# A change to a kernel

A Trainium2 kernel in raw Bass. Each change is traced through the code before it is run; then its result is given, and at the end why.

## The inputs

From the reference program:

~~~python
D_MODEL = 1024
BATCH = 1
SEQ = 256
DEPTH = 2
N_A_LAYERS = DEPTH // 2
N_B_LAYERS = DEPTH - N_A_LAYERS
A_HEADS = 16
A_HEAD_DIM = D_MODEL // A_HEADS
MOBA_BLOCK = 256
MOBA_TOPK = 3
MOBA_QCHUNK = 64
B_HEADS = 8
B_HEAD_DIM = D_MODEL // (2 * B_HEADS)
B_QBLOCK = 128
D_FF = 128 * (-(-8 * D_MODEL // (3 * 128)))
CONV_WIDTH = 3
ROPE_THETA = 500000.0
ROPE_FRACTION = 4
LN_EPS = 1e-5
SUBLN_EPS = 1e-5
DEEPNORM_ALPHA = (2 * DEPTH) ** 0.25
DEEPNORM_BETA = (8 * DEPTH) ** -0.25
kernel_name = "yoco_moba_diffattn_convffn_deepnorm"
_drawn_inputs = setup_inputs
def setup_inputs(seed: int = 0) -> dict:
    key = jax.random.key(seed)
    ks = jax.random.split(key, 16)
    D = D_MODEL
    f32 = jnp.float32
    nrm = lambda k, shape, s: jax.random.normal(k, shape, f32) * s
    x = jax.random.normal(ks[0], (BATCH, SEQ, D), f32)
    offsets = jax.random.randint(ks[1], (BATCH, 1), 0, 1024, dtype=jnp.int32)
    positions = offsets + jnp.arange(SEQ, dtype=jnp.int32)[None, :]
    qkv_scale = jnp.concatenate([jnp.ones((2 * D,), f32), jnp.full((D,), DEEPNORM_BETA, f32)])
    a_w_qkv = nrm(ks[2], (N_A_LAYERS, D, 3 * D), D ** -0.5) * qkv_scale
    a_w_o = nrm(ks[3], (N_A_LAYERS, D, D), D ** -0.5 * DEEPNORM_BETA)
    kv_scale = jnp.concatenate([jnp.ones((D,), f32), jnp.full((D,), DEEPNORM_BETA, f32)])
    w_kv_shared = nrm(ks[4], (D, 2 * D), D ** -0.5) * kv_scale
    b_w_q = nrm(ks[5], (N_B_LAYERS, D, D), D ** -0.5)
    b_w_o = nrm(ks[6], (N_B_LAYERS, D, D), D ** -0.5 * DEEPNORM_BETA)
    b_lambda = nrm(ks[7], (N_B_LAYERS, 4, B_HEAD_DIM), 0.1)
    b_subln_g = 1.0 + nrm(ks[8], (N_B_LAYERS, 2 * B_HEAD_DIM), 0.02)
    ln_g = 1.0 + nrm(ks[9], (DEPTH, 2, D), 0.02)
    ln_b = nrm(ks[10], (DEPTH, 2, D), 0.02)
    ffn_w_in = nrm(ks[11], (DEPTH, D, 2 * D_FF), D ** -0.5)
    ffn_conv_w = nrm(ks[12], (DEPTH, CONV_WIDTH, D_FF), CONV_WIDTH ** -0.5)
    ffn_conv_b = nrm(ks[13], (DEPTH, D_FF), 0.01)
    ffn_w_out = nrm(ks[14], (DEPTH, D_FF, D), D_FF ** -0.5 * DEEPNORM_BETA)
    return {"x": x, "positions": positions, "a_w_qkv": a_w_qkv, "a_w_o": a_w_o,
            "w_kv_shared": w_kv_shared, "b_w_q": b_w_q, "b_w_o": b_w_o,
            "b_lambda": b_lambda, "b_subln_g": b_subln_g, "ln_g": ln_g, "ln_b": ln_b,
            "ffn_w_in": ffn_w_in, "ffn_conv_w": ffn_conv_w, "ffn_conv_b": ffn_conv_b,
            "ffn_w_out": ffn_w_out}
def setup_inputs(seed=0):
    import zlib
    import numpy as np
    out = dict(_drawn_inputs(seed))
    spreads = {}
    factors = {'b_subln_g': 23.923, 'ffn_conv_b': 8.0}
    for name, (base, spread) in spreads.items():
        noise = np.random.default_rng([zlib.crc32(name.encode()), seed]).standard_normal(out[name].shape)
        drawn = base * np.exp(spread * noise) if base else spread * noise
        out[name] = __import__('jax').numpy.asarray(drawn.astype(out[name].dtype))
    for name, factor in factors.items():
        out[name] = (out[name] * factor).astype(out[name].dtype)
    return out
~~~

## The kernel

This version passes the check below. Parts that the changes do not touch are left out, as marked.

~~~python
import math
from contextlib import ExitStack
import concourse.bass as bass
import numpy as np
from concourse import mybir
F32 = mybir.dt.float32
F32R = mybir.dt.float32r
I32 = mybir.dt.int32
ALU = mybir.AluOpType
ACT = mybir.ActivationFunctionType
AX = mybir.AxisListType
# ... lines 12 to 17 stand in the diff
TWO_PI = 2.0 * math.pi
ROUND = 1.5 * 2.0 ** 23
def two_pi_pieces():
    rest, pieces = TWO_PI, []
# ... lines 22 to 27 left out
STEPS = {
# ... lines 29 to 39 left out
    "pv": ("PE", 0.7),
    "square": ("ACT", 0.7),
    "mean": ("DVE", 0.15),
    "subln": ("DVE", 0.5),
# ... lines 44 to 50 stand in the diff
TURN_FILLS = ("qkT", "probT", "outT")
HOP = 0.12
PATIENCE = {"split_hi": 4.0, "split_lo": 4.0, "drain": 1.0, "rope": 2.0}
def mixer_schedule(layer, first_chunk):
    A = layer == 0
    after = {}
# ... lines 57 to 67 stand in the diff
        c = chunk(*step[1:3]) if step[0] == "proj" else first_chunk + 12 + step[1] // 2
        uses[c] = step
    pair = lambda m: m // 2 if A else m
    for c in range(first_chunk + RING, first_chunk + 17):
        for half in range(2):
# ... lines 73 to 81 left out
    for cg in range(6):
        after[("drain", cg)] = [("proj", cg, 7, 1)]
        if cg + 2 < 6:
            after[("proj", cg + 2, 0, 0)].append(("drain", cg))
        if cg % 3 < 2:
            after[("rope", cg)] = [("drain", cg)]
            for f in range(2):
                after[("qkT", cg, f)] = [("rope", cg)]
# ... lines 90 to 96 stand in the diff
        add(("mask", m), ("scores", m), ("exp", m - 2))
        if m >= 2:
            after[("scores", m)].append(("mask", m - 2))
        add(("exp", m), ("mask", m), ("probT", m - 4 if A else m // 2 - 2))
        k = m if A else m // 2
        if A or m % 2:
# ... lines 103 to 105 left out
            add(("pv", k), ("probT_out", k), ("drain", 3 * g + 2), ("out_lo", pair(k) - 1) if A else ("subln", k - 1))
            if not A:
# ... lines 108 to 110 left out
                add(("outT", k), ("subln", k))
            if not A or m % 2:
                add(("out_hi", pair(k)), ("pv", k) if A else ("outT", k))
# ... lines 114 to 120 stand in the diff
    for kind, steps in kinds.items():
        if kind not in ("proj", "wo"):
            steps.sort()
    order = {"PE": [], "ACT": [], "DVE": []}
    free = dict.fromkeys(order, 0.0)
# ... lines 126 to 144 left out
        for kind, steps in waiting.items():
# ... lines 146 to 157 left out
        engine, takes = STEPS[step[0]]
# ... lines 159 to 161 left out
        free[engine] = end[step] = start + takes
# ... lines 163 to 165 left out
        elif step[0] in ("qkT_out", "probT_out") or not A and step[0] == "out_lo":
            turn_bank_free = end[step]
    return order
def yoco_trunk(nc, x, positions, a_w_qkv, a_w_o, w_kv_shared, b_w_q, b_w_o, b_lambda, b_subln_g,
               ln_g, ln_b, ffn_w_in, ffn_conv_w, ffn_conv_b, ffn_w_out, out):
    SEQ, D = x.shape[1], x.shape[2]
    LAYERS = ln_g.shape[0]
    DFF = ffn_w_out.shape[1]
    ST, KT = SEQ // P, D // P
    FT = DFF // P
    GROUPS = FT // 2
    HALF = D // 2
    ALPHA = (2 * LAYERS) ** 0.25
# ... lines 179 to 182 left out
    QKV_CHUNKS, WO_CHUNKS = 12, 4
    LAYER_CHUNKS = QKV_CHUNKS + WO_CHUNKS + 3 * GROUPS
    CHUNKS = LAYERS * LAYER_CHUNKS
    MAPS = 16
# ... lines 187 to 189 left out
    fill_of = {fill: n for n, fill in enumerate(fills)}
    def ffn_chunk(layer, i, which):
        base = layer * LAYER_CHUNKS + QKV_CHUNKS + WO_CHUNKS
# ... lines 193 to 198 stand in the diff
        def sem(name):
            return ctx.enter_context(nc.semaphore(name))
        raw = [sb(f"raw{s}", [P, CHUNK]) for s in range(RING)]
        w_hi = [sb(f"w_hi{s}", [P, CHUNK], F32R) for s in range(RING)]
        w_lo = [sb(f"w_lo{s}", [P, CHUNK], F32R) for s in range(RING)]
        xs = sb("xs", [P, ST, D])
# ... lines 205 to 210 stand in the diff
        oT_lo = sb("oT_lo", [P, KT, SEQ], F32R)
        masked = sb("masked", [P, 2, 3 * P])
        probs = sb("probs", [P, 4, 3 * P])
# ... lines 214 to 221 left out
        conv = sb("conv", [P, 2, SEQ])
        gelu = sb("gelu", [P, 2, SEQ])
        hidden = sb("hidden", [P, 2, SEQ])
        hT_hi = [sb(f"hT_hi{b}", [P, 2, SEQ], F32R) for b in range(2)]
        hT_lo = [sb(f"hT_lo{b}", [P, 2, SEQ], F32R) for b in range(2)]
# ... lines 227 to 230 left out
        stats = sb("stats", [P, ST, 2, 6])
# ... lines 232 to 235 left out
        ident = sb("ident", [P, P])
        causal = sb("causal", [P, 3 * P])
        zeros = sb("zeros", [P, 4 * P], F32R)
# ... lines 239 to 260 left out
        wide = [bank(f"wide{b}") for b in range(4)]
# ... lines 262 to 265 left out
        up_bank, gate_bank = side[0:2], side[2:4]
        raw_in = [sem(f"raw_in{s}") for s in range(RING)]
        hi_done, lo_done, chunk_used = sem("hi_done"), sem("lo_done"), sem("chunk_used")
# ... lines 269 to 271 left out
        angle_done, sines_done, lam_dot_done, lam_exp_done = (
            sem("angle_done"), sem("sines_done"), sem("lam_dot_done"), sem("lam_exp_done"))
        pool_step, act_step, dve_step = sem("pool_step"), sem("act_step"), sem("dve_step")
        xT_filled, xhi_done, xlo_done = sem("xT_filled"), sem("xhi_done"), sem("xlo_done")
        cols_filled, cols_drained = sem("cols_filled"), sem("cols_drained")
        proj_drained, rope_done = sem("proj_drained"), sem("rope_done")
        turn_filled, turn_drained = sem("turn_filled"), sem("turn_drained")
        scores_done, max_done, exp_done, norm_done = (
            sem("scores_done"), sem("max_done"), sem("exp_done"), sem("norm_done"))
# ... lines 281 to 288 stand in the diff
        @block.sync
        def _(sp):
            def load_x(st):
                sp.dma_start(xs[:, st, :], x[0, st * P:(st + 1) * P, :]).then_inc(x_in[st], 16)
            load_x(0)
            def load(c, slot, dst, src):
                if not isinstance(c, int) or c >= RING:
                    sp.wait_ge(lo_done, c - RING + 1)
                sp.dma_start(dst(raw[slot][:, :]), src).then_inc(raw_in[slot], 16)
            for layer in range(LAYERS):
                base = layer * LAYER_CHUNKS
                for cg in range(6):
                    g, mat = divmod(cg, 3)
                    if layer == 0:
                        w, col = a_w_qkv[0], mat * D + g * HALF
                    else:
# ... lines 305 to 313 stand in the diff
                    c = base + QKV_CHUNKS + t
                    load(c, c % RING, lambda r: r.rearrange("p (k n) -> p k n", k=2),
                         wo[2 * P * t:2 * P * (t + 1), :].rearrange("(k p) n -> p k n", p=P))
# ... lines 317 to 339 left out
        def _(pool):
# ... lines 341 to 367 left out
            for n in range(2 * LAYERS):
                if n % 2 == 0:
                    if n:
                        pool.wait_ge(norm_x_done, 4 * n)
# ... lines 372 to 374 left out
                if n == 2:
                    for p in range(MAPS // 2):
                        pool.wait_ge(mean_sq_done, p + 1)
# ... lines 378 to 383 stand in the diff
        @block.scalar
        def _(act):
            def split_hi(c, slot, round_of, parts=(slice(0, CHUNK),), last=True):
                act.wait_ge(raw_in[slot], round_of)
                if not isinstance(c, int) or c >= RING:
                    act.wait_ge(chunk_used, c - RING + 1)
                for part in parts:
                    ins = nc.scalar.activation(w_hi[slot][:, part], raw[slot][:, part], ACT.Copy)
                if last:
                    ins.then_inc(hi_done, 1)
            def split_static(c, half=None):
                part = slice(0, CHUNK) if half is None else slice(half * CHUNK // 2, (half + 1) * CHUNK // 2)
                if c < CHUNKS:
                    split_hi(c, c % RING, 16 * (c // RING + 1), (part,), half != 0)
            def xT_hi_part(n, fills=range(4)):
                for f in fills:
                    act.wait_ge(xT_filled, 4 * n + f + 1)
                    st, half = divmod(f, 2)
# ... lines 402 to 412 stand in the diff
            act.wait_ge(lam_dot_done, 1)
            nc.scalar.activation(lam_exp[:, :], lam_dot[:, :], ACT.Exp).then_inc(lam_exp_done, 1)
            for layer in range(LAYERS):
                base = layer * LAYER_CHUNKS
                for kind, m, *rest in schedule[layer]["ACT"]:
# ... lines 418 to 467 left out
                    elif kind == "out_hi" and layer == 0:
                        act.wait_ge(pv_done, 2 * m + 2)
                        nc.scalar.activation(oT_hi[:, m, :], out_bank[:, 0:SEQ], ACT.Copy).then_inc(ohi_done, 1)
                    elif kind == "out_hi":
# ... lines 472 to 497 stand in the diff
                    for tt in range(2):
                        act.wait_ge(conv_done, 2 * t + tt + 1)
# ... lines 500 to 520 stand in the diff
                    xT_hi_part(2 * layer + 2, (0, 1))
                    split_static(base + LAYER_CHUNKS + 1)
                    split_static(base + LAYER_CHUNKS + 2)
                    xT_hi_part(2 * layer + 2, (2, 3))
        @block.vector
        def _(dve):
            steps = {"n": 0, "i": None, "from": 0, "per": 0}
            def link(ins):
                steps["n"] += 1
                ins.then_inc(dve_step, 1)
# ... lines 531 to 537 stand in the diff
                                              ALU.subtract)
                if last:
                    ins.then_inc(lo_done, 1)
            def split_static(c, half=None):
                part = slice(0, CHUNK) if half is None else slice(half * CHUNK // 2, (half + 1) * CHUNK // 2)
                if c < CHUNKS:
                    split_lo(c, c % RING, part, half != 0)
            def xT_lo_part(n, fills):
                for f in fills:
                    dve.wait_ge(xhi_done, 4 * n + f + 1)
                    st, half = divmod(f, 2)
                    part = (slice(None), slice(4 * half, 4 * half + 4), slice(st * P, (st + 1) * P))
# ... lines 550 to 569 stand in the diff
                if st == 0:
                    dve.wait_ge(norm_in, 32 * (n // 2 + 1))
                for half in range(2):
                    cols = slice(half * HALF, (half + 1) * HALF)
                    last = nc.vector.scalar_tensor_tensor(xs[:, st, cols], xs[:, st, cols], moments[:, st, 0:1],
                                                          gain[:, n % 2, cols], ALU.subtract, ALU.mult)
                link(last)
                dve.wait_ge(std_done, ST * n + st + 1)
                for half in range(2):
# ... lines 579 to 589 stand in the diff
            for st in range(ST):
                last = nc.vector.tensor_scalar(angle[:, st, :], freq[:, :], pos_f[:, st:st + 1], None, ALU.mult)
            link(last)
# ... lines 593 to 626 left out
            for layer in range(LAYERS):
                base = layer * LAYER_CHUNKS
                for kind, m, *rest in schedule[layer]["DVE"]:
# ... lines 630 to 692 left out
                    elif kind == "out_lo":
                        dve.wait_ge(ohi_done, 8 * layer + m + 1)
                        if layer == 0:
                            nc.vector.tensor_tensor(oT_lo[:, m, :], out_bank[:, 0:SEQ], oT_hi[:, m, :].bitcast(F32),
                                                    ALU.subtract).then_inc(olo_done, 1)
                        else:
                            nc.vector.scalar_tensor_tensor(oT_lo[:, m, :], turn_bank[:, 0:SEQ], sub_gain[:, 0:1],
                                                           oT_hi[:, m, :].bitcast(F32), ALU.mult,
                                                           ALU.subtract).then_inc(turn_drained, 1)
# ... lines 702 to 742 stand in the diff
                        dve.wait_ge(hhi_done, 2 * t + tt + 1)
                        nc.vector.tensor_tensor(hT_lo[b][:, tt, :], hidden[:, tt, :], hT_hi[b][:, tt, :].bitcast(F32),
# ... lines 745 to 760 stand in the diff
                if layer + 1 < LAYERS:
                    xT_lo_part(2 * layer + 2, (0, 1))
                    split_static(base + LAYER_CHUNKS + 1)
# ... lines 764 to 770 left out
        def _(pe):
            def product(dst, a_hi, a_lo, b_hi, b_lo, start, stop):
                nc.tensor.matmul(dst, a_hi, b_hi, start=start, stop=False, skip_group_check=True)
                nc.tensor.matmul(dst, a_hi, b_lo, start=False, stop=False, skip_group_check=True)
                return nc.tensor.matmul(dst, a_lo, b_hi, start=False, stop=stop, skip_group_check=True)
            def x_transposes(n, fills=range(4)):
                for f in fills:
                    st, half = divmod(f, 2)
                    if n == 0:
                        pe.wait_ge(x_in[st], 16)
                        pe.wait_ge(consts_done, 1)
                    else:
                        pe.wait_ge(norm_x_done, 4 * (n - 1) + f + 1)
                    for k in range(4):
# ... lines 785 to 791 stand in the diff
                    j = MAPS * layer + m
# ... lines 793 to 803 stand in the diff
                        cols = slice((kt % 4) * HALF, (kt % 4 + 1) * HALF)
                        rs = slice(st * P, (st + 1) * P)
                        last = product(wide[2 * (cg % 2) + st][:, :], xT_hi[:, kt, rs], xT_lo[:, kt, rs],
                                       w_hi[c % RING][:, cols], w_lo[c % RING][:, cols], kt == 0, kt == KT - 1)
                        if kt % 4 == 3 and st == 1:
                            last.then_inc(chunk_used, 1)
                    elif kind == "qkT":
                        cg, f = m, rest[0]
# ... lines 812 to 877 left out
                    elif kind == "outT":
                        pe.wait_ge(head_done, m + 1)
                        pe.wait_ge(turn_drained, fill_of[(1, "outT", m)])
                        for st in range(ST):
# ... lines 882 to 890 stand in the diff
                                pe.wait_ge(turn_drained, fill_of[(1, "outT", kt)] + 1)
                            if kt % 2 == 0:
                                pe.wait_ge(lo_done, c + 1)
# ... lines 894 to 912 stand in the diff
                        for kt in range(KT):
                            cols = slice(kt * 2 * P + tt * P, kt * 2 * P + (tt + 1) * P)
# ... lines 915 to 955 stand in the diff
    from concourse import bacc
    from concourse.bass_utils import run_bass_kernel_spmd
    nc = bacc.Bacc("TRN2", target_bir_lowering=False, num_devices=1)
    arrays, args = {}, []
    for name in _INS:
        a = np.ascontiguousarray(inputs[name])
        arrays[f"in_{name}"] = a
        args.append(nc.dram_tensor(f"in_{name}", a.shape, mybir.dt.from_np(a.dtype), kind="ExternalInput").ap())
    shape = inputs["x"].shape
    args.append(nc.dram_tensor("out_0", shape, F32, kind="ExternalOutput").ap())
# ... lines 966 to 968 left out
~~~

## The check

Each version is built for the chip and then run in the instruction-level simulator with its race detector on. The run must end, and the outputs must be finite and agree with the reference within bounds. A version can fail by a data race, a semaphore race, a deadlock, NaN or inf, wrong values, a read of memory that it has not written, or a refusal by the build. The simulator fills memory that was never written with NaN and refuses most reads of bytes that still belong to an earlier tile. The race detector takes semaphore waits and drains, with what follows from them, as order. Queue order serves between TensorE's matmuls and transposes, except in the row-tile case below; on another engine it does not order a compute instruction's write after an earlier compute instruction's read, whatever the distance. It also counts as data races, when nothing orders them, two engines on one PSUM bank and 32-partition quadrant, reads included; two matmuls from different row tiles of one tiling mode into one bank and quadrant; and two Pool instructions in which different Q7 cores both read or both write the same 16 partitions, the cores being counted from each operand's start partition. A wait on an engine's compute instruction covers its earlier compute instructions. Most reads of SBUF or PSUM bytes last written under another tensor's name are refused, padding included.

## Change 1, to the kernel above

~~~diff
--- before.py
+++ after.py
@@ -12,6 +12,8 @@
 P = 128
 RING = 3
 CHUNK = 2048
+FIRST = 3
+PIECES = 4
 MASKED = -1e30
 SUM_EPS = 1e-5
 ROPE_THETA = 500000.0
@@ -44,7 +46,7 @@
     "outT": ("PE", 0.2),
     "out_hi": ("ACT", 0.3),
     "out_lo": ("DVE", 0.4),
-    "wo": ("PE", 1.3),
+    "wo": ("PE", 0.65),
     "split_hi": ("ACT", 0.96),
     "split_lo": ("DVE", 1.15),
 }
@@ -57,11 +59,14 @@
     def add(step, *needs):
         after[step] = [n for n in needs if n in after]
     chunk = lambda cg, kt: first_chunk + 2 * cg + kt // 4
-    products = [("proj", 0, kt, 0) for kt in range(8)] + [("proj", 1, kt, 0) for kt in range(4)]
-    products += [("proj", 0, kt, 1) for kt in range(8)] + [("proj", 1, kt, 1) for kt in range(4)]
+    ahead = [] if A else [("proj", 1, kt, 0) for kt in range(4)]
+    products = [("proj", 0, kt, 0) for kt in range(8)] + ahead + [("proj", 0, kt, 1) for kt in range(8)]
+    products += [("proj", 1, kt, st) for kt in range(4) for st in range(2) if ("proj", 1, kt, st) not in ahead]
     products += [("proj", cg, kt, st) for cg in range(1, 6) for kt in range(4 if cg == 1 else 0, 8) for st in range(2)]
-    products += [("wo", kt, st) for kt in range(4) for st in range(2)]
-    products += [("wo", kt, st) for st in range(2) for kt in range(4, 8)]
+    products += [("wo", kt, st, half) for kt in range(4) for st in range(2) for half in range(2)]
+    products += [("wo", kt, 0, half) for half in range(2) for kt in range(4, 8)]
+    products += [("wo", kt, 1, half) for kt in range(4, 6) for half in range(2)]
+    products += [("wo", kt, 1, half) for half in range(2) for kt in range(6, 8)]
     previous = None
     uses = {}
     for step in products:
@@ -90,7 +95,7 @@
                 after[("qkT_out", cg, f)] = [("qkT", cg, f)]
             if cg >= 3:
                 after[("drain", cg)].append(("qkT", cg - 3, 1))
-    after[("wo", 0, 0)].append(("drain", 5))
+    after[("wo", 0, 0, 0)].append(("drain", 5))
     for m in range(16):
         g, f = m // 8, m // 4 % 2
         after[("scores", m)] = [("qkT_out", 3 * g, f), ("qkT_out", 3 * g + 1, f)]
@@ -114,7 +119,8 @@
                 add(("out_lo", pair(k)), ("out_hi", pair(k)))
     for kt in range(8):
         for st in range(2):
-            after[("wo", kt, st)].append(("out_lo", kt))
+            for half in range(2):
+                after[("wo", kt, st, half)].append(("out_lo", kt))
     kinds = {}
     for step in after:
         kinds.setdefault(step[0], []).append(step)
@@ -193,6 +199,10 @@
         if which == 2:
             return base + 3 * i + 2 if isinstance(i, int) and i == GROUPS - 1 else base + 3 * i + 4
         return base + 3 * i - 1 + which if not isinstance(i, int) or i > 0 else base + which
+    def up_of(first, tt):
+        return wide[2 + tt][:, 0:SEQ] if first else up_bank[tt][:, 0:SEQ]
+    def gate_of(first, tt):
+        return wide[2 + tt][:, SEQ:2 * SEQ] if first else gate_bank[tt][:, 0:SEQ]
     with ExitStack() as ctx:
         def sb(name, shape, dt=F32):
             return ctx.enter_context(nc.sbuf_tensor(name, shape, dt))
@@ -205,6 +215,7 @@
         xT_hi = sb("xT_hi", [P, KT, SEQ], F32R)
         xT_lo = sb("xT_lo", [P, KT, SEQ], F32R)
         rows = [sb("q_rows", [P, ST, HALF]), sb("k_rows", [P, ST, HALF])]
+        token_rows = rows[0]
         headT = [sb("qT", [P, KT, SEQ]), sb("kT", [P, KT, SEQ])]
         v_rows = sb("v_rows", [P, ST, D])
         oT_hi = sb("oT_hi", [P, KT, SEQ], F32R)
@@ -281,8 +292,11 @@
         pv_done, squares_done, eps_done, mean_sq_done, rms_done, head_done = (
             sem("pv_done"), sem("squares_done"), sem("eps_done"), sem("mean_sq_done"), sem("rms_done"), sem("head_done"))
         ohi_done, olo_done = sem("ohi_done"), sem("olo_done")
-        y0_done, var_done, std_done, norm_x_done = sem("y0_done"), sem("var_done"), sem("std_done"), sem("norm_x_done")
+        y_done, var_done, std_done, norm_x_done = sem("y_done"), sem("var_done"), sem("std_done"), sem("norm_x_done")
         up0_done, gate0_done = sem("up0_done"), sem("gate0_done")
+        first_in = [sem(f"first_in{c}") for c in range(FIRST)]
+        hi_pieces, lo_pieces = sem("hi_pieces"), sem("lo_pieces")
+        tokens_done, tokens_out, first_done = sem("tokens_done"), sem("tokens_out"), sem("first_done")
         tap_done, conv_done, gelu_done, hidden_done = sem("tap_done"), sem("conv_done"), sem("gelu_done"), sem("hidden_done")
         hhi_done, hlo_done = sem("hhi_done"), sem("hlo_done")
         block = ctx.enter_context(nc.Block())
@@ -305,9 +319,15 @@
                         w, col = (b_w_q[0], g * HALF) if mat == 0 else (w_kv_shared, (mat - 1) * D + g * HALF)
                     for h in range(2):
                         c = base + 2 * cg + h
-                        load(c, c % RING, lambda r: r.rearrange("p (k n) -> p k n", k=4),
-                             w[4 * P * h:4 * P * (h + 1), col:col + HALF].rearrange("(k p) n -> p k n", p=P))
-                        if c == 0:
+                        src = w[4 * P * h:4 * P * (h + 1), col:col + HALF].rearrange("(k p) n -> p k n", p=P)
+                        if c < FIRST:
+                            sp.dma_start(raw[c][:, 0:CHUNK // 2].rearrange("p (k n) -> p k n", k=2),
+                                         src[:, 0:2, :]).then_inc(first_in[c], 16)
+                            sp.dma_start(raw[c][:, CHUNK // 2:CHUNK].rearrange("p (k n) -> p k n", k=2),
+                                         src[:, 2:4, :]).then_inc(raw_in[c], 16)
+                        else:
+                            load(c, c % RING, lambda r: r.rearrange("p (k n) -> p k n", k=4), src)
+                        if c == 1:
                             load_x(1)
                 wo = (a_w_o if layer == 0 else b_w_o)[0]
                 for t in range(WO_CHUNKS):
@@ -378,6 +398,14 @@
                         nc.gpsimd.tensor_tensor(rms_inv[:, p % 2, :], mean_sq[:, p % 2, :], minus_half[:, :],
                                                 ALU.pow).then_inc(rms_done, 1)
                 for st in range(ST):
+                    if n % 2 == 0 and st == 1:
+                        c = (n // 2) * LAYER_CHUNKS + QKV_CHUNKS + WO_CHUNKS + 1
+                        pool.wait_ge(hi_done, c + 1)
+                        pool.wait_ge(lo_done, c)
+                        for part in (slice(0, CHUNK // 2), slice(CHUNK // 2, CHUNK)):
+                            last = nc.gpsimd.tensor_tensor(w_lo[c % RING][:, part], raw[c % RING][:, part],
+                                                           w_hi[c % RING][:, part].bitcast(F32), ALU.subtract)
+                        last.then_inc(lo_done, 1)
                     pool.wait_ge(var_done, ST * n + st + 1)
                     nc.gpsimd.tensor_tensor(std_inv[:, st:st + 1], var_eps[:, st:st + 1], minus_half[:, 0:1],
                                             ALU.pow).then_inc(std_done, 1)
@@ -402,11 +430,19 @@
                     nc.scalar.activation(xT_hi[:, 4 * half:4 * half + 4, st * P:(st + 1) * P],
                                          side[f][:, :].rearrange("p (k q) -> p k q", k=4),
                                          ACT.Copy).then_inc(xhi_done, 1)
-            xT_hi_part(0, (0, 1))
-            split_static(0)
+            def first_piece(c, q):
+                act.wait_ge(*((first_in[c], 16) if q < PIECES // 2 else (raw_in[c], 16)))
+                part = slice(q * CHUNK // PIECES, (q + 1) * CHUNK // PIECES)
+                nc.scalar.activation(w_hi[c][:, part], raw[c][:, part], ACT.Copy).then_inc(
+                    hi_pieces if q < PIECES - 1 else hi_done, 1)
+            for fill in range(2):
+                xT_hi_part(0, (fill,))
+                first_piece(0, fill)
+            for c, q in ((0, 2), (0, 3), (1, 0), (1, 1), (1, 2), (1, 3)):
+                first_piece(c, q)
             xT_hi_part(0, (2, 3))
-            split_static(1)
-            split_static(2)
+            for q in range(PIECES):
+                first_piece(2, q)
             act.wait_ge(angle_done, 1)
             nc.scalar.activation(sines[:, 0], angle[:, :, :], ACT.Sin)
             nc.scalar.activation(sines[:, 1], angle[:, :, :], ACT.Sin, scale=0.5).then_inc(sines_done, 1)
@@ -472,26 +508,37 @@
                         act.wait_ge(turn_filled, fill_of[(1, "outT", m)] + 1)
                         nc.scalar.activation(oT_hi[:, m, :], turn_bank[:, 0:SEQ], ACT.Copy,
                                              scale=sub_gain[:, 0:1]).then_inc(ohi_done, 1)
-                xT_hi_part(2 * layer + 1)
-                split_static(base + QKV_CHUNKS + WO_CHUNKS + 1)
-                split_static(base + QKV_CHUNKS + WO_CHUNKS + 2)
+                c = base + QKV_CHUNKS + WO_CHUNKS
+                split_static(c + 1, 0)
+                xT_hi_part(2 * layer + 1, (0, 1))
+                split_static(c + 1, 1)
+                split_static(c + 2)
+                xT_hi_part(2 * layer + 1, (2, 3))
                 def ffn_group(i, peeled):
                     t = GROUPS * layer + i
                     cu, cg = ffn_chunk(layer, i, 0), ffn_chunk(layer, i, 1)
-                    at = 1 if peeled == "loop" else i
+                    at = 2 if peeled == "loop" else i
+                    first = peeled == "first"
                     slot_u, slot_g = ffn_chunk(layer, at, 0) % RING, ffn_chunk(layer, at, 1) % RING
                     def split_after(c, slot):
                         if peeled == "loop":
-                            first = ffn_chunk(layer, 1, 0) + {slot_u: 0, slot_g: 1}.get(slot, 2) + RING
-                            split_hi(c + RING, slot, 16 * (first // RING + 1) + 16 * (i - 1))
+                            loop_first = ffn_chunk(layer, 2, 0) + {slot_u: 0, slot_g: 1}.get(slot, 2) + RING
+                            split_hi(c + RING, slot, 16 * (loop_first // RING + 1) + 16 * (i - 2))
                         else:
                             split_static(c + RING)
+                    if first:
+                        for st in range(ST):
+                            act.wait_ge(*((tokens_done, layer + 1) if st == 0 else (chunk_used, cg + 1)))
+                            nc.scalar.activation(token_rows[:, st, :], wide[st][:, :], ACT.Copy).then_inc(tokens_out, 1)
+                            split_after((cu, cg)[st], (slot_u, slot_g)[st])
                     for tt in range(2):
-                        if tt == 0:
-                            act.wait_ge(up0_done, t + 1)
+                        if first:
+                            act.wait_ge(first_done, 2 * layer + tt + 1)
+                        elif tt == 0:
+                            act.wait_ge(up0_done, t - layer)
                         else:
                             act.wait_ge(chunk_used, cu + 1)
-                        nc.scalar.activation(conv[:, tt, :], up_bank[tt][:, 0:SEQ], ACT.Identity,
+                        nc.scalar.activation(conv[:, tt, :], up_of(first, tt), ACT.Identity,
                                              scale=conv_cols[:, layer, bass.ds(2 * FT + 2 * i + tt, 1)],
                                              bias=conv_cols[:, layer, bass.ds(3 * FT + 2 * i + tt, 1)]
                                              ).then_inc(tap_done, 1)
@@ -500,21 +547,23 @@
                         if peeled == "loop" or t > 0:
                             act.wait_ge(hidden_done, 2 * t + tt - 1)
                         nc.scalar.activation(gelu[:, tt, :], conv[:, tt, :], ACT.Gelu_apprx_tanh).then_inc(gelu_done, 1)
-                    split_after(cu, slot_u)
-                    if peeled != "last":
-                        split_after(cg, slot_g)
+                    if not first:
+                        split_after(cu, slot_u)
+                        if peeled != "last":
+                            split_after(cg, slot_g)
                     into = hT_hi[1 if peeled == "last" else 0]
                     for tt in range(2):
                         act.wait_ge(hidden_done, 2 * t + tt + 1)
-                        if tt == 0 and peeled == "loop":
+                        if tt == 0 and peeled in ("second", "loop"):
                             act.wait_ge(chunk_used, cg + 2)
                         nc.scalar.activation(into[:, tt, :], hidden[:, tt, :], ACT.Copy).then_inc(hhi_done, 1)
                     if peeled == "last":
                         split_after(cg, slot_g)
-                    if peeled == "loop":
+                    if peeled in ("second", "loop"):
                         split_after(cg + 1, (slot_g + 1) % RING)
                 ffn_group(0, "first")
-                with act.Fori(1, GROUPS - 1) as i:
+                ffn_group(1, "second")
+                with act.Fori(2, GROUPS - 1) as i:
                     ffn_group(i, "loop")
                 ffn_group(GROUPS - 1, "last")
                 if layer + 1 < LAYERS:
@@ -531,7 +580,7 @@
                 if steps["i"] is None:
                     dve.wait_ge(dve_step, steps["n"])
                 else:
-                    dve.wait_ge(dve_step, steps["n"] + (steps["i"] - 1) * steps["per"])
+                    dve.wait_ge(dve_step, steps["n"] + (steps["i"] - 2) * steps["per"])
             def split_lo(c, slot, part=slice(0, CHUNK), last=True):
                 dve.wait_ge(hi_done, c + 1)
                 ins = nc.vector.tensor_tensor(w_lo[slot][:, part], raw[slot][:, part], w_hi[slot][:, part].bitcast(F32),
@@ -550,20 +599,19 @@
                     nc.vector.tensor_tensor(xT_lo[part], side[f][:, :].rearrange("p (k q) -> p k q", k=4),
                                             xT_hi[part].bitcast(F32), ALU.subtract).then_inc(xlo_done, 1)
             def residual(n, st):
-                if st == 0:
-                    dve.wait_ge(y0_done, n + 1)
-                else:
-                    dve.wait_ge(chunk_used, (n // 2) * LAYER_CHUNKS + (QKV_CHUNKS + WO_CHUNKS if n % 2 == 0
-                                                                       else LAYER_CHUNKS))
                 for half in range(2):
                     part = xs[:, st, half * HALF:(half + 1) * HALF]
-                    last = nc.vector.scalar_tensor_tensor(part, part, ALPHA, wide[2 * st + half][:, :],
-                                                          ALU.mult, ALU.add)
+                    if (st, half) == (1, 1):
+                        dve.wait_ge(chunk_used, (n // 2) * LAYER_CHUNKS + (QKV_CHUNKS + WO_CHUNKS if n % 2 == 0
+                                                                           else LAYER_CHUNKS))
+                    else:
+                        dve.wait_ge(y_done, 3 * n + 2 * st + half + 1)
+                    link(nc.vector.scalar_tensor_tensor(part, part, ALPHA, wide[2 * st + half][:, :], ALU.mult, ALU.add))
+                    last = nc.vector.bn_stats(stats[:, st, half, :], part)
+                    if half == 0 and st == 1 and n % 2 == 0:
+                        xT_lo_part(n + 1, (0, 1))
                 link(last)
             def layer_norm(n, st):
-                for half in range(2):
-                    last = nc.vector.bn_stats(stats[:, st, half, :], xs[:, st, half * HALF:(half + 1) * HALF])
-                link(last)
                 link(nc.vector.bn_aggr(moments[:, st, :], stats[:, st, :, :].rearrange("p a b -> p (a b)")))
                 nc.vector.tensor_scalar(var_eps[:, st:st + 1], moments[:, st, 1:2], SUM_EPS, None,
                                         ALU.add).then_inc(var_done, 1)
@@ -579,11 +627,19 @@
                     cols = slice(half * HALF, (half + 1) * HALF)
                     nc.vector.scalar_tensor_tensor(xs[:, st, cols], xs[:, st, cols], std_inv[:, st:st + 1],
                                                    shift[:, n % 2, cols], ALU.mult, ALU.add).then_inc(norm_x_done, 1)
-            xT_lo_part(0, (0, 1))
-            split_static(0)
+            def first_piece(c, q):
+                dve.wait_ge(*((hi_pieces, (PIECES - 1) * c + q + 1) if q < PIECES - 1 else (hi_done, c + 1)))
+                part = slice(q * CHUNK // PIECES, (q + 1) * CHUNK // PIECES)
+                nc.vector.tensor_tensor(w_lo[c][:, part], raw[c][:, part], w_hi[c][:, part].bitcast(F32),
+                                        ALU.subtract).then_inc(lo_pieces if q < PIECES - 1 else lo_done, 1)
+            for fill in range(2):
+                xT_lo_part(0, (fill,))
+                first_piece(0, fill)
+            for c, q in ((0, 2), (0, 3), (1, 0), (1, 1), (1, 2), (1, 3)):
+                first_piece(c, q)
             xT_lo_part(0, (2, 3))
-            split_static(1)
-            split_static(2)
+            for q in range(PIECES):
+                first_piece(2, q)
             dve.wait_ge(small_in, 16 * 8)
             dve.wait_ge(consts_done, 1 + ROT)
             link(nc.vector.tensor_copy(pos_f[:, :], pos_i[:, :]))
@@ -702,41 +758,48 @@
                 residual(2 * layer, 0)
                 layer_norm(2 * layer, 0)
                 residual(2 * layer, 1)
-                xT_lo_part(2 * layer + 1, (0, 1))
                 layer_norm(2 * layer, 1)
                 xT_lo_part(2 * layer + 1, (2, 3))
-                split_static(base + QKV_CHUNKS + WO_CHUNKS + 1)
+                dve.wait_ge(lo_done, base + QKV_CHUNKS + WO_CHUNKS + 2)
                 split_static(base + QKV_CHUNKS + WO_CHUNKS + 2)
                 def ffn_group(i, peeled):
                     t = GROUPS * layer + i
                     cu, cg = ffn_chunk(layer, i, 0), ffn_chunk(layer, i, 1)
-                    at = 1 if peeled == "loop" else i
+                    at = 2 if peeled == "loop" else i
+                    first = peeled == "first"
                     slot_u, slot_g = ffn_chunk(layer, at, 0) % RING, ffn_chunk(layer, at, 1) % RING
                     def split_after(c, slot):
                         if peeled == "loop":
                             split_lo(c + RING, slot)
                         else:
                             split_static(c + RING)
+                    if first:
+                        split_after(cu, slot_u)
+                        split_after(cg, slot_g)
                     for tt in range(2):
+                        up = up_of(first, tt)
                         dve.wait_ge(tap_done, 2 * t + tt + 1)
-                        link(nc.vector.scalar_tensor_tensor(conv[:, tt, 1:SEQ], up_bank[tt][:, 0:SEQ - 1],
+                        link(nc.vector.scalar_tensor_tensor(conv[:, tt, 1:SEQ], up[:, 0:SEQ - 1],
                                                             conv_cols[:, layer, bass.ds(FT + 2 * i + tt, 1)],
                                                             conv[:, tt, 1:SEQ], ALU.mult, ALU.add))
-                        nc.vector.scalar_tensor_tensor(conv[:, tt, 2:SEQ], up_bank[tt][:, 0:SEQ - 2],
+                        nc.vector.scalar_tensor_tensor(conv[:, tt, 2:SEQ], up[:, 0:SEQ - 2],
                                                        conv_cols[:, layer, bass.ds(2 * i + tt, 1)],
                                                        conv[:, tt, 2:SEQ], ALU.mult, ALU.add).then_inc(conv_done, 1)
-                    split_after(cu, slot_u)
+                    if not first:
+                        split_after(cu, slot_u)
                     for tt in range(2):
                         dve.wait_ge(gelu_done, 2 * t + tt + 1)
-                        if tt == 0:
-                            dve.wait_ge(gate0_done, t + 1)
+                        if first:
+                            dve.wait_ge(first_done, 2 * layer + tt + 1)
+                        elif tt == 0:
+                            dve.wait_ge(gate0_done, t - layer)
                         else:
                             dve.wait_ge(chunk_used, cg + 1)
                         if peeled == "loop" or t > 0:
                             dve.wait_ge(hhi_done, 2 * t + tt - 1)
-                        nc.vector.tensor_tensor(hidden[:, tt, :], gelu[:, tt, :], gate_bank[tt][:, 0:SEQ],
+                        nc.vector.tensor_tensor(hidden[:, tt, :], gelu[:, tt, :], gate_of(first, tt),
                                                 ALU.mult).then_inc(hidden_done, 1)
-                    if peeled != "last":
+                    if peeled in ("second", "loop"):
                         split_after(cg, slot_g)
                     b = 1 if peeled == "last" else 0
                     for tt in range(2):
@@ -745,16 +808,17 @@
                                                 ALU.subtract).then_inc(hlo_done, 1)
                     if peeled == "last":
                         split_after(cg, slot_g)
-                    if peeled == "loop":
+                    if peeled in ("second", "loop"):
                         split_after(cg + 1, (slot_g + 1) % RING)
                 ffn_group(0, "first")
+                ffn_group(1, "second")
                 before = steps["n"]
                 LINKS = 2
-                with dve.Fori(1, GROUPS - 1) as i:
+                with dve.Fori(2, GROUPS - 1) as i:
                     steps["i"], steps["per"] = i, LINKS
                     ffn_group(i, "loop")
                 assert steps["n"] == before + LINKS
-                steps["n"], steps["i"] = before + LINKS * (GROUPS - 2), None
+                steps["n"], steps["i"] = before + LINKS * (GROUPS - 3), None
                 ffn_group(GROUPS - 1, "last")
                 residual(2 * layer + 1, 0)
                 layer_norm(2 * layer + 1, 0)
@@ -785,7 +849,7 @@
                         last = nc.tensor.transpose(side[f][:, k * P:(k + 1) * P],
                                                    xs[:, st, (4 * half + k) * P:(4 * half + k + 1) * P], ident[:, :])
                     last.then_inc(xT_filled, 1)
-            x_transposes(0)
+            x_transposes(0, (0, 1))
             for layer in range(LAYERS):
                 base = layer * LAYER_CHUNKS
                 for kind, m, *rest in schedule[layer]["PE"]:
@@ -793,11 +857,15 @@
                     if kind == "proj":
                         cg, (kt, st) = m, rest
                         c = base + 2 * cg + kt // 4
+                        if cg == 0 and layer and kt == 0:
+                            x_transposes(2 * layer, (2 * st, 2 * st + 1))
+                        if layer == 0 and (cg, kt, st) == (0, 6, 0):
+                            x_transposes(0, (2, 3))
                         if cg == 0 and kt % 4 == 0:
-                            if layer and kt == 0:
-                                x_transposes(2 * layer, (2 * st, 2 * st + 1))
                             pe.wait_ge(xlo_done, 8 * layer + 2 * st + kt // 4 + 1)
-                        if kt % 4 == 0:
+                        if c < FIRST and kt % 4 < PIECES - 1:
+                            pe.wait_ge(lo_pieces, (PIECES - 1) * c + kt % 4 + 1)
+                        elif c < FIRST or kt % 4 == 0:
                             pe.wait_ge(lo_done, c + 1)
                         if kt == 0 and st == 0 and cg >= 2:
                             pe.wait_ge(proj_drained, 12 * layer + 2 * cg - 2)
@@ -882,9 +950,11 @@
                             last = nc.tensor.transpose(turn_bank[:, st * P:(st + 1) * P], head_out[:, st, :], ident[:, :])
                         last.then_inc(turn_filled, 1)
                     elif kind == "wo":
-                        kt, st = m, rest[0]
+                        kt, (st, half) = m, rest
                         c = base + QKV_CHUNKS + kt // 2
-                        if st == 0:
+                        if (kt, st, half) == (6, 1, 1):
+                            x_transposes(2 * layer + 1, (0, 1))
+                        if st == 0 and half == 0:
                             if layer == 0:
                                 pe.wait_ge(olo_done, kt + 1)
                             else:
@@ -894,19 +964,32 @@
                             if kt == 0:
                                 pe.wait_ge(proj_drained, 12 * layer + 12)
                         rs = slice(st * P, (st + 1) * P)
-                        for half in range(2):
-                            cols = slice((2 * (kt % 2) + half) * HALF, (2 * (kt % 2) + half + 1) * HALF)
-                            last = product(wide[2 * st + half][:, :], oT_hi[:, kt, rs], oT_lo[:, kt, rs],
-                                           w_hi[c % RING][:, cols], w_lo[c % RING][:, cols], kt == 0, kt == KT - 1)
-                        if st == 1 and kt % 2 == 1:
+                        cols = slice((2 * (kt % 2) + half) * HALF, (2 * (kt % 2) + half + 1) * HALF)
+                        last = product(wide[2 * st + half][:, :], oT_hi[:, kt, rs], oT_lo[:, kt, rs],
+                                       w_hi[c % RING][:, cols], w_lo[c % RING][:, cols], kt == 0, kt == KT - 1)
+                        if st == 1 and half == 1 and kt % 2 == 1:
                             last.then_inc(chunk_used, 1)
                         elif kt == KT - 1:
-                            last.then_inc(y0_done, 1)
-                x_transposes(2 * layer + 1)
-                for b in range(4):
-                    nc.tensor.matmul(wide[b][:, :], zeros[:, 0:P], zeros[:, :], start=True, stop=True)
-                pe.wait_ge(xlo_done, 8 * layer + 8)
-                def features(banks, slot, free, done0):
+                            last.then_inc(y_done, 1)
+                cu, cg = ffn_chunk(layer, 0, 0), ffn_chunk(layer, 0, 1)
+                for st in range(ST):
+                    if st == 1:
+                        x_transposes(2 * layer + 1, (2, 3))
+                    for n, c in enumerate((cu, cg)):
+                        if st == 0:
+                            pe.wait_ge(lo_done, c + 1)
+                        for kt in range(KT):
+                            if n == 0 and kt % 4 == 0:
+                                pe.wait_ge(xlo_done, 8 * layer + 4 + 2 * st + kt // 4 + 1)
+                            rs = slice(st * P, (st + 1) * P)
+                            cols = slice(kt * 2 * P, (kt + 1) * 2 * P)
+                            last = product(wide[st][:, n * 2 * P:(n + 1) * 2 * P], xT_hi[:, kt, rs], xT_lo[:, kt, rs],
+                                           w_hi[c % RING][:, cols], w_lo[c % RING][:, cols], kt == 0, kt == KT - 1)
+                        if st == 1:
+                            last.then_inc(chunk_used, 1)
+                        elif n == 1:
+                            last.then_inc(tokens_done, 1)
+                def features(banks, slot, free, done0, between=None):
                     for tt in range(2):
                         if free is not None:
                             pe.wait_ge(*free[tt])
@@ -915,41 +998,67 @@
                             last = product(banks[tt][:, 0:SEQ], w_hi[slot][:, cols], w_lo[slot][:, cols],
                                            xT_hi[:, kt, :], xT_lo[:, kt, :], kt == 0, kt == KT - 1)
                         last.then_inc(done0 if tt == 0 else chunk_used, 1)
-                def second_product(i, slot, sts, final=False):
-                    if 0 in sts:
-                        pe.wait_ge(lo_done, ffn_chunk(layer, i, 2) + 1)
-                        pe.wait_ge(hlo_done, 2 * (GROUPS * layer + i) + 2)
-                    b = 1 if final else 0
-                    for st in sts:
-                        rs = slice(st * P, (st + 1) * P)
-                        for tt in range(2):
-                            for half in range(2):
-                                cols = slice((2 * tt + half) * HALF, (2 * tt + half + 1) * HALF)
-                                last = product(wide[2 * st + half][:, :], hT_hi[b][:, tt, rs], hT_lo[b][:, tt, rs],
-                                               w_hi[slot][:, cols], w_lo[slot][:, cols], False, final and tt == 1)
-                        if st == 1:
-                            last.then_inc(chunk_used, 1)
-                        elif final:
-                            last.then_inc(y0_done, 1)
+                        if tt == 0 and between:
+                            between()
+                def first_group_transposes():
+                    pe.wait_ge(tokens_out, ST * (layer + 1))
+                    for tt in range(2):
+                        for which in range(2):
+                            for st in range(ST):
+                                col = (2 * which + tt) * P
+                                last = nc.tensor.transpose(wide[2 + tt][:, which * SEQ + st * P:which * SEQ + (st + 1) * P],
+                                                           token_rows[:, st, col:col + P], ident[:, :])
+                        last.then_inc(first_done, 1)
+                def zero_y():
+                    pe.wait_ge(conv_done, 2 * GROUPS * layer + 2)
+                    pe.wait_ge(hidden_done, 2 * GROUPS * layer + 2)
+                    for b in range(4):
+                        nc.tensor.matmul(wide[b][:, :], zeros[:, 0:P], zeros[:, :], start=True, stop=True)
+                def second_product(slot, b, st, half, stop=False):
+                    rs = slice(st * P, (st + 1) * P)
+                    for tt in range(2):
+                        cols = slice((2 * tt + half) * HALF, (2 * tt + half + 1) * HALF)
+                        last = product(wide[2 * st + half][:, :], hT_hi[b][:, tt, rs], hT_lo[b][:, tt, rs],
+                                       w_hi[slot][:, cols], w_lo[slot][:, cols], False, stop and tt == 1)
+                    return last
+                def second_ready(i):
+                    pe.wait_ge(lo_done, ffn_chunk(layer, i, 2) + 1)
+                    pe.wait_ge(hlo_done, 2 * (GROUPS * layer + i) + 2)
                 def ffn_group(i, peeled):
                     t = GROUPS * layer + i
-                    at = 1 if peeled == "loop" else i
-                    first = peeled == "first"
+                    at = 2 if peeled == "loop" else i
+                    second = peeled == "second"
+                    slot_g = ffn_chunk(layer, at, 1) % RING
                     pe.wait_ge(lo_done, ffn_chunk(layer, i, 0) + 1)
                     features(up_bank, ffn_chunk(layer, at, 0) % RING,
-                             None if first else [(conv_done, 2 * t - 1), (conv_done, 2 * t)], up0_done)
+                             None if second else [(conv_done, 2 * t - 1), (conv_done, 2 * t)], up0_done,
+                             first_group_transposes if second else None)
                     pe.wait_ge(lo_done, ffn_chunk(layer, i, 1) + 1)
-                    features(gate_bank, ffn_chunk(layer, at, 1) % RING,
-                             None if first else [(hidden_done, 2 * t - 1), (hidden_done, 2 * t)], gate0_done)
-                    if peeled == "loop":
-                        second_product(i - 1, (ffn_chunk(layer, at, 1) + 1) % RING, range(ST))
-                ffn_group(0, "first")
-                with pe.Fori(1, GROUPS - 1) as i:
+                    features(gate_bank, slot_g,
+                             None if second else [(hidden_done, 2 * t - 1), (hidden_done, 2 * t)], gate0_done)
+                    if second:
+                        zero_y()
+                    if peeled != "last":
+                        second_ready(i - 1)
+                        for st in range(ST):
+                            for half in range(2):
+                                last = second_product((slot_g + 1) % RING, 0, st, half)
+                        last.then_inc(chunk_used, 1)
+                ffn_group(1, "second")
+                with pe.Fori(2, GROUPS - 1) as i:
                     ffn_group(i, "loop")
                 ffn_group(GROUPS - 1, "last")
                 for st in range(ST):
-                    for i in (GROUPS - 2, GROUPS - 1):
-                        second_product(i, ffn_chunk(layer, i, 2) % RING, (st,), i == GROUPS - 1)
+                    for half in range(2):
+                        for i in (GROUPS - 2, GROUPS - 1):
+                            if (st, half) == (0, 0):
+                                second_ready(i)
+                            final = i == GROUPS - 1
+                            last = second_product(ffn_chunk(layer, i, 2) % RING, final, st, half, final)
+                            if (st, half) == (1, 1):
+                                last.then_inc(chunk_used, 1)
+                            elif final:
+                                last.then_inc(y_done, 1)
 _INS = ["x", "positions", "a_w_qkv", "a_w_o", "w_kv_shared", "b_w_q", "b_w_o", "b_lambda", "b_subln_g", "ln_g",
         "ln_b", "ffn_w_in", "ffn_conv_w", "ffn_conv_b", "ffn_w_out"]
 def kernel(**inputs):
~~~

### Trace

**Step 1. Hunks, in order.**
- Constants FIRST=3 and PIECES=4.
- Schedule: the cost of `wo` is halved, `wo` steps gain `half`, and layer 0's projections are reordered.
- `up_of` and `gate_of` name `wide[2+tt]` for the first FFN group. `token_rows` aliases `rows[0]`.
- Semaphores: `y0_done` becomes `y_done`. New are `first_in[3]`, `hi_pieces`, `lo_pieces`, `tokens_done`, `tokens_out`, `first_done`.
- SP: chunks 0-2 load as two DMAs, and `load_x(1)` comes after chunk 1.
- Pool: makes one `w_lo` chunk per layer and increments `lo_done`.
- ACT: pieces for chunks 0-2, chunk 17 split in halves, token copies, a peeled "second" group.
- DVE: the same pieces, a new `residual`, loop base 2.
- PE: transposes moved, token-major first group, late zeroing, `second_product` per half.

**Step 2. Start-up.** For c<3 the DMAs write columns 0:1024 (`first_in[c]`) and 1024:2048 (`raw_in[c]`). Each reaches 16 on its own semaphore, so no wait can be met by the other. ACT piece q covers 512 columns, with `first_in` for q 0,1 and `raw_in` for q 2,3. `hi_pieces` reaches 3c+q+1, and q=3 raises `hi_done`. DVE waits for those same values. PE waits `lo_pieces >= 3c+kt%4+1`, or `lo_done >= c+1` at kt%4==3. Piece (1,1) is `lo_pieces` 5, and kt=5 waits for 3+1+1=5. The numbers agree, and chunk 3 falls to the kt%4==0 arm.

**Step 3. Does start-up deadlock?** PE makes fills 2,3 just before (0,6,0). ACT and DVE finish all of chunks 0 and 1 before asking for fill 2, and PE up to kt=5 needs only fills 0,1 and those pieces. st=1 then waits `xlo_done` 3 and 4. No cycle. `chunk_used` is raised at (0,3,1), (0,7,1), (1,3,1), in chunk order for both layers.

**Step 4. The wo order.** For kt 4..7, st=0 runs half 0 and then half 1. Next come (4,1,0),(4,1,1),(5,1,0),(5,1,1),(6,1,0),(7,1,0),(6,1,1),(7,1,1). Chunk 14 is released at (5,1,1) and chunk 15 at (7,1,1). `y_done` gets 1,2,3 at (7,0,0),(7,0,1),(7,1,0). `residual` waits 3n+2st+half+1, hence 1,2,3, then `chunk_used` 16. Each bank has had its last write by then.

**Step 5. Transposes at (6,1,1).** Could they overwrite side banks still in use? (7,0,0) has already waited for out_lo 7. They also wait for `norm_x_done` from `layer_norm(2l,0)`, which DVE reaches after `y_done` 2 and Pool's st=0 pow. DVE then sits in `residual(.,1)` at `xT_lo_part(n+1,(0,1))` until ACT's `xhi_done`. ACT's half split of chunk 17 before that needs, besides its load, only `chunk_used` 15, already raised at (5,1,1). The chain moves.

**Step 6. DVE dependencies in residual.** Each in-place update passes through `link` before `bn_stats` reads it. The final `link(last)` covers both statistics before `bn_aggr`. These links lie outside the loop.

**Step 7. Two engines raising `lo_done`.** Could a wait be met by the wrong one? Layer 0: Pool has c=17 and waits `hi_done` 18 and `lo_done` 17, then raises it to 18. DVE does `dve.wait_ge(lo_done, base + QKV_CHUNKS + WO_CHUNKS + 2)`, which is 18, before splitting chunk 18. The increments form one chain. `w_lo[2]` was last read for chunk 14, and `hi_done` 18 carries ACT's `chunk_used` 15. SP reloads raw slot 2 for chunk 20 after `lo_done` 18. Pool touches SBUF only, from partition 0 each time, so no core sees another's partitions. Layer 1 shifts every value by 49.

**Step 8. Token-major product.** Bank `wide[st]` takes columns 0:256, then 256:512. The second start clears the bank's bits, but the first group is complete and its data stays, as the Trainium skill's PSUM page says. Overwriting `wide[0]` and `wide[1]` waits for `xlo_done` 5, after DVE read both. st=1 waits 7 and 8, after `residual` read `wide[3]`. `lo_done` 18 for gate chunk 17 comes from Pool, whose inputs need only fills 0,1.

**Step 9. Token copies and return.** ACT copies `wide[0]` after `tokens_done`, then splits 19 after `chunk_used` 17. It copies `wide[1]` after 18 and splits 20. Both 512-column rows are written before `tokens_out` 2, which PE awaits. Columns (2*which+tt)*128 match up 0,1 and gate 0,1. Old q rows were read by PE's earlier qkT. The transposes write `wide[2]` and `wide[3]`, each followed by `first_done`. ACT reads up, and DVE follows through `tap_done`, so no bank has two users at once.

**Step 10. Zeroing y.** `zero_y` waits for `conv_done` 2 and `hidden_done` 2 (24 in layer 1), so the last DVE reads of `wide[2:4]` are over. `tokens_out` covers `wide[0:2]`. The zero matmuls use start=True on full banks, so later start=False products add to zero.

**Step 11. Groups.** GROUPS=11. Relative chunks are u0,g0,u1,g1,w0 = 0..4, then i=2 has 5,6 and consumes w1=7. Group 1 splits 21,22,23 absolute. Trip i=2 splits 24,25,26. i=9 splits 45,46,47, and the last splits 48,49. ACT's raw count at chunk 24 is 16*9=144, equal to 16*(24//3+1). `up0_done` waits t-layer: 1 at t=1, 11 at t=12, and each layer adds ten. Group 1's hhi waits `chunk_used` 21, raised after w0's product, before `hT_hi[0]` is overwritten.

**Step 12. Loop links.** The wait is n+(i-2)*2, zero extra at i=2. Eight trips give 2*(GROUPS-3). Correct. `conv` rewritten in group 1 follows `hidden_done`, which follows the earlier gelu reads.

**Step 13. Tail.** The final banks add i=9 then i=10. Only (1,1) raises `chunk_used`, to 48 and 49. Others raise `y_done` to 4,5,6. `second_ready` needs `lo_done` 48 and 49, and DVE raises both before its residual.

**Step 14. Unseen.** Scheduler lines 126-165 and SP's FFN loop are left out. Printed users of the longer `wo` tuple unpack it correctly.

**Step 15. Weighing.** No fault was met. The riskiest access is Pool's write of `w_lo` with a shared `lo_done`, closed by DVE's wait for base+18 and Pool's wait for c. Next is `wide` reuse, closed by `zero_y`'s two waits. The forecast is a pass, with some doubt left for the unseen scheduler lines.

Verdict before the run: it passes the check (chance of passing: 86 in 100).

### Result

The version passed the check.

## Why change 1 passed

A near version failed with a data race:

~~~text
PsumBankConflict: PSUM bank conflict (core 0): DVE READ(wide2) and the earlier Activation READ(wide2) both use PSUM bank 2, partitions 0-31, and nothing orders them: the earlier instruction is Activation instruction #138 and engine DVE is only synchronized with Activation instructions through #137.
Prior Instruction I-618 : ACT Activation wait:S[first_up_done]>=1 out=[dt.float32@conv_set+256:[[512, 128], [1, 256]]] in=[dt.float32@wide2_set+256:[[512, 128], [1, 256]], dt.float32@conv_cols_set+67:[[176, 128], [1, 1]], dt.float32@conv_cols_set+45:[[176, 128], [1, 1]], 0] func=ActivationFunctionType.Identity  update:S[tap_done]++1
[cut]
~~~

From that version to this one (the hunks that bear on the fault; one other is left out):

~~~diff
--- before.py
+++ after.py
@@ -201,7 +201,7 @@
         return base + 3 * i - 1 + which if not isinstance(i, int) or i > 0 else base + which
     def up_of(first, tt):
-        return wide[2][:, tt * SEQ:(tt + 1) * SEQ] if first else up_bank[tt][:, 0:SEQ]
+        return wide[2 + tt][:, 0:SEQ] if first else up_bank[tt][:, 0:SEQ]
     def gate_of(first, tt):
-        return wide[3][:, tt * SEQ:(tt + 1) * SEQ] if first else gate_bank[tt][:, 0:SEQ]
+        return wide[2 + tt][:, SEQ:2 * SEQ] if first else gate_bank[tt][:, 0:SEQ]
     with ExitStack() as ctx:
         def sb(name, shape, dt=F32):
@@ -535,5 +534,5 @@
                     for tt in range(2):
                         if first:
-                            act.wait_ge(first_up_done, layer + 1)
+                            act.wait_ge(first_done, 2 * layer + tt + 1)
                         elif tt == 0:
                             act.wait_ge(up0_done, t - layer)
@@ -792,5 +791,5 @@
                         dve.wait_ge(gelu_done, 2 * t + tt + 1)
                         if first:
-                            dve.wait_ge(first_gate_done, layer + 1)
+                            dve.wait_ge(first_done, 2 * layer + tt + 1)
                         elif tt == 0:
                             dve.wait_ge(gate0_done, t - layer)
@@ -1004,10 +1003,11 @@
                 def first_group_transposes():
                     pe.wait_ge(tokens_out, ST * (layer + 1))
-                    for dst, done, col in ((wide[2], first_up_done, 0), (wide[3], first_gate_done, 2 * P)):
-                        for tt in range(2):
+                    for tt in range(2):
+                        for which in range(2):
                             for st in range(ST):
-                                last = nc.tensor.transpose(dst[:, tt * SEQ + st * P:tt * SEQ + (st + 1) * P],
-                                                           token_rows[:, st, col + tt * P:col + (tt + 1) * P], ident[:, :])
-                        last.then_inc(done, 1)
+                                col = (2 * which + tt) * P
+                                last = nc.tensor.transpose(wide[2 + tt][:, which * SEQ + st * P:which * SEQ + (st + 1) * P],
+                                                           token_rows[:, st, col:col + P], ident[:, :])
+                        last.then_inc(first_done, 1)
                 def zero_y():
                     pe.wait_ge(conv_done, 2 * GROUPS * layer + 2)
~~~

The easiest place to break is the first FFN group, where ACT and DVE read the same PSUM results in turn. ACT's `Identity` activation reads `up_of(first, tt)` and raises `tap_done`. DVE waits `dve.wait_ge(tap_done, 2 * t + tt + 1)` and reads the same half. That wait orders DVE only after ACT's read for that `tt`, while ACT may go on to `tt`=1.

`return wide[2 + tt][:, 0:SEQ]` keeps this sound: ACT's second read is in `wide[3]` while DVE reads `wide[2]`. The gate halves share those banks, but DVE alone reads them. PE writes all four blocks of a bank before `last.then_inc(first_done, 1)`, and both readers wait `2 * layer + tt + 1`, so PE may fill `wide[3]` while `wide[2]` is read.

The near version put both up halves in `wide[2]`. Its message shows ACT reading `wide2_set+256` into `conv_set+256`, the `tt`=1 read, as instruction #138, with DVE synchronized only through #137. The DVE instruction is cut off; it is likely the `tt`=0 tap.

The deciding rule is in the message: two engines' reads of one bank and partitions 0-31 need an order. The Trainium skill's PSUM page agrees, counting ScalarE and VectorE reads as a collision even at disjoint columns. This version on a chip: not run.

The trace in hindsight. The forecast was right. Step 9 decided it: it placed the returned blocks in `wide[2]` and `wide[3]`, each followed by `first_done`, and closed the readers with `tap_done`. It did not spell out that ACT's `tt`=1 read can overlap DVE's `tt`=0 read and is safe only because the banks differ. The recounts hold: `hi_done` 18 and `lo_done` 17 for chunk 17, `chunk_used` 21 in group 1, 144 for chunk 24, eight trips, `y_done` 4, 5, 6. Step 14 left open the scheduler lines and SP's FFN loop; the pass settles that doubt for the simulator, as it does the shared `lo_done` of step 7.

To carry over. When a result shared by ACT and DVE moves to another PSUM bank, pair each engine's read for one `tt` with the other's for the next `tt`. A per-half wait does not cover the other engine's read of a later half, so halves that share a 32-partition quadrant need separate banks or a further wait.
